# A change to a kernel

A Trainium2 kernel in Tile for eight cores. Each change is traced through the code before it is run; then its result is given, and at the end why.

## The inputs

From the reference program:

~~~python
D_MODEL = 1024
BATCH = 1
SEQ = 512
DEPTH = 1
D_MIX = D_MODEL
D_ATTN = D_MIX // 2
N_ATTN_HEADS = 8
HEAD_DIM = D_ATTN // N_ATTN_HEADS
D_CONV = D_MIX - D_ATTN
CONV_WIDTH = 31
Q_BLOCK = 128
D_IN_PROJ = 3 * D_ATTN + N_ATTN_HEADS + 2 * D_CONV
N_KEYS = 128
N_EXPERTS = N_KEYS * N_KEYS
PEER_HEADS = 8
PEER_QUERY_DIM = 256
PEER_HALF = PEER_QUERY_DIM // 2
PEER_TOPK = 16
PEER_CHUNK = 128
D_PLE = 256
EPS = 1e-6
LN_EPS = 1e-5
kernel_name = "hymba_fox_conformer_peer_layer"
_drawn_inputs = setup_float32
def setup_float32(seed: int = 0) -> dict:
    key = jax.random.key(0)
    ks = jax.random.split(key, 24)
    f32 = jnp.float32
    nrm = lambda k, shape, sc: jax.random.normal(k, shape, f32) * sc
    gain = lambda k, shape: 1.0 + 0.05 * jax.random.normal(k, shape, f32)
    L = DEPTH
    return {
        "x": nrm(ks[0], (BATCH, SEQ, D_MODEL), 1.0),
        "p": nrm(ks[1], (DEPTH, BATCH, SEQ, D_PLE), 1.0),
        "ln_mix": gain(ks[2], (L, D_MODEL)),
        "w_in": nrm(ks[3], (L, D_MODEL, D_IN_PROJ), D_MODEL ** -0.5),
        "b_fgate": 2.0 + 0.5 * jax.random.normal(ks[4], (L, N_ATTN_HEADS), f32),
        "q_norm": gain(ks[5], (L, HEAD_DIM)),
        "k_norm": gain(ks[6], (L, HEAD_DIM)),
        "conv_w": nrm(ks[7], (L, CONV_WIDTH, 1, D_CONV), CONV_WIDTH ** -0.5),
        "conv_b": nrm(ks[8], (L, D_CONV), 0.02),
        "conv_ln_g": gain(ks[9], (L, D_CONV)),
        "conv_ln_b": nrm(ks[10], (L, D_CONV), 0.02),
        "attn_out_norm": gain(ks[11], (L, D_ATTN)),
        "conv_out_norm": gain(ks[12], (L, D_CONV)),
        "w_out": nrm(ks[13], (L, D_MIX, D_MODEL), D_MIX ** -0.5),
        "ln_ffn": gain(ks[14], (L, D_MODEL)),
        "w_peer_q": nrm(ks[15], (L, D_MODEL, PEER_HEADS * PEER_QUERY_DIM), D_MODEL ** -0.5),
        "sub_keys1": nrm(ks[16], (L, N_KEYS, PEER_HALF), PEER_HALF ** -0.5),
        "sub_keys2": nrm(ks[17], (L, N_KEYS, PEER_HALF), PEER_HALF ** -0.5),
        "expert_u": nrm(ks[18], (L, N_EXPERTS, D_MODEL), D_MODEL ** -0.5),
        "expert_v": nrm(ks[19], (L, N_EXPERTS, D_MODEL), PEER_HEADS ** -0.5),
        "ln_pl": gain(ks[20], (L, D_MODEL)),
        "w_pl_gate": nrm(ks[21], (L, D_MODEL, D_MODEL), D_MODEL ** -0.5),
        "w_pl_proj": nrm(ks[22], (L, D_PLE, D_MODEL), D_PLE ** -0.5),
    }
def setup_float32(seed=0):
    import zlib
    import numpy as np
    out = dict(_drawn_inputs(seed))
    spreads = {}
    factors = {'conv_ln_b': 3.472, 'ln_pl': 8.0}
    for name, (base, spread) in spreads.items():
        noise = np.random.default_rng([zlib.crc32(name.encode()), seed]).standard_normal(out[name].shape)
        drawn = base * np.exp(spread * noise) if base else spread * noise
        out[name] = __import__('jax').numpy.asarray(drawn.astype(out[name].dtype))
    for name, factor in factors.items():
        out[name] = (out[name] * factor).astype(out[name].dtype)
    return out
def setup_inputs():
    return {k: jnp.asarray(v).astype(jnp.bfloat16) for k, v in setup_float32(0).items()}
~~~

## The kernel

This version passes the check below. Parts that the changes do not touch are left out, as marked.

~~~python
import numpy as np
import ml_dtypes
import concourse.bass as bass
import concourse.tile as tile
from concourse import mybir
F32 = mybir.dt.float32
BF = mybir.dt.bfloat16
I32 = mybir.dt.int32
AF = mybir.ActivationFunctionType
OP = mybir.AluOpType
AX = mybir.AxisListType
PSUM = bass.MemoryType.PSUM
GROUPS = [list(range(8))]
ALL = ("core_a", "core_b", "hbm")
def input_shard_spec():
    return {
        "b_fgate": (None, ALL),
# ... lines 18 to 20 left out
        "expert_v": (None, ALL, None),
    }
def bc(ap, axis, n):
    u = ap.unsqueeze(axis)
    shape = list(u.shape)
    shape[axis] = n
# ... lines 27 to 33 stand in the diff
    out = outs[0]
    ET = mybir.EngineType
    order = tc.manual_schedule(engines={ET.PE, ET.DVE, ET.Activation, ET.SP})
    order.__enter__()
    S.preload_act_table_set("natural_log_exp_and_others")
    pid = G.partition_id()
    def after(inst, dep):
        tc.add_manual_dep(inst.ins, dep.ins.name,
                          mybir.DependencyInfo(mybir.DependencyClass.Sync, mybir.DependencyReason.DATA), reason="order")
        return inst
    def behind(inst, dep):
        tc.add_manual_dep(inst.ins, dep.ins.name,
                          mybir.DependencyInfo(mybir.DependencyClass.NoSync, mybir.DependencyReason.DATA), reason="order")
# ... lines 47 to 52 stand in the diff
    def t_(shape, dt, name, a=None, b=None):
        a, b = LIFE.get(name, (0, 5)) if a is None else (a, b)
        size = int(np.prod(shape[1:])) * (4 if dt in (F32, I32) else 2)
        size = -(-size // 64) * 64
        off = 0
        for lo, hi in sorted((lo, hi) for lo, hi, pa_, pb_ in placed if pa_ <= b and a <= pb_):
            if off + size <= lo:
                break
            off = max(off, hi)
        placed.append((off, off + size, a, b))
        return sb.tile(list(shape), dt, name=name, offset=off)
    def PA(shape=(128, 512), dt=F32):
        return pa.tile(list(shape), dt, name="pa_t", tag="pa")
    def PB(shape=(128, 512), dt=F32):
        return pb.tile(list(shape), dt, name="pb_t", tag="pb")
# ... lines 68 to 85 left out
    code = np.zeros(NC_, np.int32)
    for a0, na, nb, off in SEGS:
# ... lines 88 to 93 left out
    ci_d = nc.inline_tensor(np.ascontiguousarray(ci), name="cst_i")
    x = ins["x"][0]
    xT = t_((128, 8, 512), BF, "xT")
    def colraw(name, src, n, eng):
        tb = t_((128, n), BF, name + "_b")
        with nc.allow_non_contiguous_dma(reason="gain column"):
            eng.dma_start(tb[:], src.rearrange("(c p) -> p c", p=128))
        return tb
# ... lines 102 to 105 left out
    gmix_b = colraw("gmix", ins["ln_mix"][0], 8, D)
    D.dma_start_transpose(xT[:, :, 0:256], x[0:256, :])
    S.dma_start_transpose(xT[:, :, 256:512], x[256:512, :])
    win = t_((128, 8, 324), BF, "win")
    w_in = ins["w_in"][0].rearrange("(c p) n -> p c n", p=128)
    with nc.allow_non_contiguous_dma(reason="one gate column"):
        G.dma_start(win[:, :, 320:321], w_in[:, :, bass.ds(pid + 1536, 1)])
    for n, base in enumerate([0, 512, 1024, 1544, 2056]):
        G.dma_start(win[:, :, n * 64:(n + 1) * 64], w_in[:, :, bass.ds(pid * 64 + base, 64)])
    cb = t_(cbf.shape, BF, "cb")
    D.dma_start(cb[:], cb_d[:, :])
    ident = cb[:, 0:128]
    neg = cb[:, 128:256]
    selj_t = cb[:, 256:512].rearrange("p (j m) -> p j m", j=4)
# ... lines 120 to 136 stand in the diff
    with nc.allow_non_contiguous_dma(reason="conv bias"):
        cbias_b = t_((64, 1), BF, "cbias_b")
        G.dma_start(cbias_b[:], ins["conv_b"].rearrange("a c -> c a"))
# ... lines 140 to 167 stand in the diff
    G.iota(iotam[:], [[1, 128], [0, 16]], base=0, channel_multiplier=0, allow_small_or_imprecise_dtypes=True)
    wq = t_((128, 8, 2048), BF, "wq")
    wq_d = ins["w_peer_q"][0].rearrange("(c p) n -> p c n", p=128)
    def warm(n):
        wps = PB((128, 512))
        for _ in range(n):
            T.matmul(wps[:], wsc[:, 0:128], wsc[:], start=True, stop=True)
    wsc = t_((128, 512), BF, "wsc")
    V.memset(wsc[:], 0.0)
    warm(20)
    eps6 = t_((128, 1), F32, "eps6")
    V.memset(eps6[:], 1e-6)
    mhalf = t_((128, 1), F32, "mhalf")
    V.memset(mhalf[:], -0.5)
    one = t_((128, 1), F32, "one")
    V.memset(one[:], 1.0)
    uT = t_((128, 544), BF, "uT")
    V.memset(uT[:], 0.0)
    qkn = t_((128, 4, 2, 72), BF, "qkn")
    V.memset(qkn[:, :, 0, 64:67], 1.0)
    lf = t_((128, 2, 4), F32, "lf")
    V.memset(lf[:, 1, :], 0.0)
    gmix = colf("gmix", gmix_b, 8)
    xg = t_((128, 8, 512), BF, "xg")
    xsq = t_((128, 8, 512), BF, "xsq")
    zf = t_((128, 4, 320), F32, "zf")
    sqk = t_((128, 4, 128), F32, "sqk")
    ssk = t_((128, 4, 2), F32, "ssk")
    rs_ps = PB((128, 2, 4))
    def x_half(hf):
        hs = slice(hf * 256, hf * 256 + 256)
# ... lines 199 to 205 stand in the diff
        for c in range(8):
            T.matmul(rs_ps[:, 0, i:i + 1], xsq[:, c, i * 128:(i + 1) * 128], ones_b[:, 0:1], start=(c == 0), stop=(c == 7))
    def z_mm(i):
        zp = PA((128, 320))
        for c in range(8):
            T.matmul(zp[:], xg[:, c, i * 128:(i + 1) * 128], win[:, c, 0:320], start=(c == 0), stop=(c == 7))
        return zp
    def z_out(i, zp):
        S.activation(sqk[:, i, :], zp[:, 0:128], AF.Square)
        S.activation(zf[:, i, :], zp[:], AF.Copy)
    def z_red(i):
        V.tensor_reduce(ssk[:, i, :], sqk[:, i, :].rearrange("p (a d) -> p a d", a=2), AX.X, OP.add)
    x_half(0)
# ... lines 219 to 232 stand in the diff
    sums(2)
    sums(3)
    z2 = z_mm(2)
    z3 = z_mm(3)
    warm(4)
# ... lines 238 to 243 stand in the diff
    r = t_((128, 4), F32, "r")
    S.activation(r[:], ms[:], AF.Ln)
    S.activation(r[:], r[:], AF.Exp, scale=-0.5)
    epq = t_((128, 4), F32, "epq")
    V.tensor_scalar(epq[:], ms[:], 64e-6, None, OP.mult)
    fl = t_((128, 4), F32, "fl")
    V.tensor_tensor(fl[:], rs_ps[:, 1, :], r[:], OP.mult)
    V.tensor_scalar(fl[:], fl[:], bff[:, 0:1], None, OP.add)
    fa = t_((128, 4), F32, "fa")
    V.scalar_tensor_tensor(fa[:], fl[:], -1.0, fl[:], OP.mult, OP.min)
    S.activation(fa[:], fa[:], AF.Exp)
    S.activation(fa[:], fa[:], AF.Ln, bias=one[:])
    z_out(2, z2)
# ... lines 257 to 262 stand in the diff
        V.tensor_tensor(lf[:, 1, i:i + 1], lf[:, 1, i - 1:i], lf[:, 0, i - 1:i], OP.add)
# ... lines 264 to 269 stand in the diff
    S.activation(ssk[:], ssk[:], AF.Ln, scale=1.0 / 64)
    S.activation(ssk[:], ssk[:], AF.Exp, scale=-0.5)
    V.tensor_tensor(ag[:, 2:4, :], zf[:, 2:4, 192:320], bc(r[:, 2:4], 2, 128), OP.mult)
    eg = t_((128, 4, 64), F32, "eg")
    V.tensor_scalar(eg[:], ag[:, :, 64:128], -1.0, 40.0, OP.mult, OP.min)
    S.activation(eg[:], eg[:], AF.Exp)
    S.activation(eg[:], eg[:], AF.Ln, bias=one[:])
    S.activation(eg[:], eg[:], AF.Exp, scale=-1.0)
    Fn = t_((128, 4), F32, "Fn")
    qt0 = t_((128, 4, 64), F32, "qt0")
    zqk = zf[:, :, 0:128].rearrange("p i (a d) -> p i a d", a=2)
    V.tensor_scalar(Fn[:], F_ps[:], -1.0, None, OP.mult)
    V.tensor_tensor(qt0[:], zqk[:, :, 0, :], bc(ssk[:, :, 0], 2, 64), OP.mult)
# ... lines 283 to 287 left out
    ud = t_((128, 4, 2, 64), BF, "ud")
# ... lines 289 to 292 left out
    qaT = t_((67, 512), BF, "qaT")
    kaT = t_((67, 512), BF, "kaT")
# ... lines 295 to 306 left out
    vn = t_((128, 4, 64), BF, "vn")
    ysa = t_((128, 4, 64), BF, "ysa")
    ysc = t_((128, 4, 64), BF, "ysc")
    pes = [t_((128, 512), BF, "pe%d" % i) for i in range(4)]
    pTs = [t_((128, 512), BF, "pT%d" % i) for i in range(4)]
    nm = t_((128, 4), F32, "nm")
    sm = t_((128, 4), F32, "sm")
    rc = t_((128, 4), F32, "rc")
    cps = PA((64, 512))
    def conv(m0, m1):
        for m in range(m0, m1):
            T.matmul(cps[:], dw[:, m, :], uT[:, 2 * m:2 * m + 512], start=(m == 0), stop=(m == 15))
    sps = {}
    def a_s(i):
        W = (i + 1) * 128
        sp = PA((128, 512))
        T.matmul(sp[:, 0:W], qaT[:, i * 128:(i + 1) * 128], kaT[:, 0:W], start=True, stop=False)
        T.matmul(sp[:, W - 128:W], ident, neg, start=False, stop=True)
        V.tensor_reduce(nm[:, i:i + 1], sp[:, 0:W], AX.X, OP.max, negate=True)
        S.activation(pes[i][:, 0:W], sp[:, 0:W], AF.Exp, bias=nm[:, i:i + 1], accum_out=sm[:, i:i + 1])
    def a_t(i):
        tp = PB((128, 512), BF)
        for kb in range(i + 1):
            T.transpose(tp[:, kb * 128:(kb + 1) * 128], pes[i][:, kb * 128:(kb + 1) * 128], ident)
        V.tensor_copy(pTs[i][:, 0:(i + 1) * 128], tp[:, 0:(i + 1) * 128])
    def a_v(i):
        op = PB((128, 64))
        for kb in range(i + 1):
            T.matmul(op[:], pTs[i][:, kb * 128:(kb + 1) * 128], vn[:, kb, :], start=(kb == 0), stop=(kb == i))
        sps[i] = op
# ... lines 337 to 365 stand in the diff
            (recv,) = cc.sems
            inc = cc.remote_dma_broadcast_einops(dst, src, remote_sem=recv, **kw)
            cc.wait_inc(recv, inc, acquire=[dst])
    yrc = t_((128, 4, 64), BF, "yrc")
    exch(yrc[:].rearrange("p i c -> p (i c)"), ysc[:].rearrange("p i c -> p (i c)"), "e1c", rearrange="R (S j) c -> S (R j) c")
    a_v(2)
    a_o(2)
    a_t(3)
    a_v(3)
    a_o(3)
    yra = t_((128, 4, 64), BF, "yra")
    exch(yra[:].rearrange("p i c -> p (i c)"), ysa[:].rearrange("p i c -> p (i c)"), "e1a", rearrange="R (S j) c -> S (R j) c")
# ... lines 378 to 391 stand in the diff
    stp = PB((128, 2, 4))
    T.matmul(stp[:].rearrange("p a i -> p (a i)"), selm, st[:].rearrange("p a i -> p (a i)"), start=True, stop=True)
    mo = t_((128, 2, 4), F32, "mo")
    V.tensor_scalar(mo[:], stp[:], 1.0 / 512, None, OP.mult)
    rv = t_((128, 4), F32, "rv")
    mu2 = t_((128, 4), F32, "mu2")
    V.tensor_tensor(mu2[:], mo[:, 1, :], mo[:, 1, :], OP.mult)
    V.tensor_tensor(mu2[:], mo[:, 0, :], mu2[:], OP.subtract)
    V.tensor_scalar(rv[:], mu2[:], 0.0, 1e-5, OP.max, OP.add)
    S.activation(rv[:], rv[:], AF.Ln)
    S.activation(rv[:], rv[:], AF.Exp, scale=-0.5)
    t0 = t_((128, 4, 64), F32, "t0")
    V.tensor_tensor(t0[:], yrc[:], bc(mo[:, 1, :], 2, 64), OP.subtract)
# ... lines 405 to 408 left out
    e0 = t_((128, 4, 64), F32, "e0")
# ... lines 410 to 413 left out
    s1 = t_((128, 4), F32, "s1")
# ... lines 415 to 418 left out
    ra = t_((128, 4), F32, "ra")
# ... lines 420 to 423 left out
    yn = t_((128, 4, 128), BF, "yn")
    ta = t_((128, 4, 64), F32, "ta")
    V.tensor_tensor(ta[:], yra[:], bc(ra[:], 2, 64), OP.mult)
    s2 = t_((128, 4), F32, "s2")
# ... lines 428 to 431 left out
    rcv = t_((128, 4), F32, "rcv")
    S.activation(rcv[:], sp2[:], AF.Ln, bias=eps6[:], scale=1.0 / 512)
    S.activation(rcv[:], rcv[:], AF.Exp, scale=-0.5)
    V.tensor_tensor(t0[:], t0[:], bc(gains[:, 1, :], 1, 4), OP.mult)
    V.tensor_tensor(yn[:, :, 0:64], ta[:], bc(gains[:, 0, :], 1, 4), OP.mult)
    V.tensor_tensor(yn[:, :, 64:128], t0[:], bc(rcv[:], 2, 64), OP.mult)
    yT = t_((128, 8, 4, 16), BF, "yT")
    tp = PB((128, 4, 128), BF)
    for i in range(4):
        T.transpose(tp[:, i, :], yn[:, i, :], ident)
    V.tensor_copy(yT[:].rearrange("p r i j -> p i r j"), tp[:].rearrange("p i (r j) -> p i r j", r=8))
    for n in range(8):
        for R in range(8):
            T.matmul(hp[:, n, :], wo[:, R, n * 128:(n + 1) * 128], yT[:, R, :, :].rearrange("p i j -> p (i j)"),
# ... lines 446 to 454 stand in the diff
    gffn = colf("gffn", gffn_b, 8)
    gpl = colf("gpl", gpl_b, 8)
    hg = t_((128, 8, 64), F32, "hg")
    V.tensor_tensor(hg[:], hp[:], bc(gffn[:], 2, 64), OP.mult)
    h_nat(0, 3)
    ssp = PB((128, 64))
    for n in range(8):
        T.matmul(ssp[:], ones_b, hsq[:, n, :], start=(n == 0), stop=(n == 7))
    h_nat(3, 8)
    rb = t_((128, 64), F32, "rb")
    S.activation(rb[:], ssp[:], AF.Ln, bias=eps6[:], scale=1.0 / 1024)
    S.activation(rb[:], rb[:], AF.Exp, scale=-0.5)
    S.preload_act_table_set("gelu_apprx_tanh_and_others")
    xn = t_((128, 8, 64), BF, "xn")
    V.tensor_tensor(xn[:], hg[:], bc(rb[:], 1, 8), OP.mult)
    V.tensor_copy(hT[:], hp[:])
# ... lines 471 to 477 stand in the diff
    for i in range(2, 4):
        D.dma_start_transpose(UT[:, :, i * 512:(i + 1) * 512], eu[i * 512:(i + 1) * 512, :])
    qT = t_((128, 2, 2, 8, 32), BF, "qT")
    for hh in range(2):
        qp = PB((128, 8, 64))
        for m in range(8):
            col = (hh * 8 + m) * 128
            for c in range(8):
                T.matmul(qp[:, m, :], wq[:, c, col:col + 128], xn[:, c, :], start=(c == 0), stop=(c == 7))
        for f in range(2):
            dstv = qT[:, f, :, hh * 4:(hh + 1) * 4, :].rearrange("p a h t -> p h a t")
# ... lines 489 to 493 left out
    vv = t_((128, 16, 1024), BF, "vv")
# ... lines 495 to 497 left out
    wp = t_((128, 2, 1024), BF, "wp")
    D.dma_start(wp[:], ins["w_pl_proj"][0].rearrange("(c p) n -> p c n", p=128))
    wg = t_((128, 8, 1024), BF, "wg")
    D.dma_start(wg[:], ins["w_pl_gate"][0].rearrange("(c p) n -> p c n", p=128))
    ha = t_((128, 16, 4, 8, 16), BF, "ha")
    def u_block(e):
        up = PA((128, 8, 64))
        for c in range(8):
            T.matmul(up[:], UT[:, c, e * 128:(e + 1) * 128], xall[:, :, c, :], start=(c == 0), stop=(c == 7))
        S.activation(ha[:, e, :, :, :], up[:].rearrange("p r (i j) -> p i r j", i=4), AF.Gelu_apprx_tanh)
    s_all = []
    for a in range(2):
        s_ps = PB((128, 2, 2, 128))
        for f in range(2):
            for rr in range(2):
                T.matmul(s_ps[:, f, rr, :], qT[:, f, a, 4 * rr:4 * rr + 4, :].rearrange("p h t -> p (h t)"),
# ... lines 514 to 573 stand in the diff
        V.reciprocal(zs[:], zs[:])
        V.tensor_tensor(val[:, 2, :].rearrange("p (r k) -> p r k", r=2), eg2[:], bc(zs[:], 2, 16), OP.mult)
        vT = wk.tile([128, 3, 32], BF, name="vT")
        V.transpose(vT[:].rearrange("p n k -> p (n k)"), val[:].rearrange("p n k -> p (n k)"))
        return vT
    galls = []
    def g_chunk(a, vT, ch, gsend):
        ts = slice(ch * 16, ch * 16 + 16)
        p1 = wk.tile([128, 128, 16], BF, name="p1")
        p2 = wk.tile([128, 128, 16], BF, name="p2")
        V.tensor_tensor(p2[:], iotam[:], bc(vT[:, 1, ts], 1, 128), OP.is_equal)
        V.tensor_tensor(p1[:], iotam[:], bc(vT[:, 0, ts], 1, 128), OP.is_equal)
        V.tensor_tensor(p1[:], p1[:], bc(vT[:, 2, ts], 1, 128), OP.mult)
        for q4 in range(4):
            gp = PB((128, 4, 128))
            for tt in range(4):
                k = q4 * 4 + tt
                T.matmul(gp[:, tt, :], p2[:, :, k], p1[:, :, k], start=True, stop=True)
            t0_ = ch * 16 + q4 * 4
            S.activation(gsend[:, :, :, t0_:t0_ + 4].rearrange("p c i t -> p t (c i)"), gp[:], AF.Copy)
    def g_send(a, gsend):
        gall = t_((128, 8, 16, 32), BF, "gall%d" % a)
        exch(gall[:].rearrange("p r i t -> p r (i t)"), gsend[:].rearrange("p s i t -> p s (i t)"), "e3%d" % a,
             rearrange="R p S f -> S p R f")
        galls.append(gall)
    def mul_tile(j):
        g = galls[j // 2][:].rearrange("p r e (i j) -> p i e r j", i=2)[:, j % 2]
# ... lines 601 to 619 stand in the diff
            T.matmul(ps0[:], lw, vv[:, e, 0:512], start=(e == 0), stop=(e == 15))
            T.matmul(ps1[:], lw, vv[:, e, 512:1024], start=(e == 0), stop=(e == 15))
# ... lines 622 to 628 stand in the diff
    u_block(2)
    vT0 = topk_b(*tk0)
    for e in range(3, 8):
        u_block(e)
    g_chunk(0, vT0, 0, gsends[0])
    u_block(8)
    u_block(9)
    g_chunk(0, vT0, 1, gsends[0])
    g_send(0, gsends[0])
    tk1 = topk_a(1)
    u_block(10)
    u_block(11)
    vT1 = topk_b(*tk1)
    u_block(12)
    u_block(13)
# ... lines 644 to 721 stand in the diff
~~~

## The check

Each version is built for the chip and then run in the instruction-level simulator with its race detector on. The run must end, and the outputs must be finite and agree with the reference within bounds. A version can fail by a data race, a semaphore race, a deadlock, NaN or inf, wrong values, a read of memory that it has not written, or a refusal by the build. The simulator fills memory that was never written with NaN and refuses most reads of bytes that still belong to an earlier tile. Tile gives a tile its slot at its first write; tiles of one tag take their slots in the order in which the code first writes them, while other ready work may be reordered; a deadlock over slots is found when the kernel is built. The race detector takes semaphore waits and drains, with what follows from them, as order. Queue order serves between TensorE's matmuls and transposes, except in the row-tile case below; on another engine it does not order a compute instruction's write after an earlier compute instruction's read, whatever the distance. It also counts as data races, when nothing orders them, two engines on one PSUM bank and 32-partition quadrant, reads included; two matmuls from different row tiles of one tiling mode into one bank and quadrant; and two Pool instructions in which different Q7 cores both read or both write the same 16 partitions, the cores being counted from each operand's start partition. A wait on an engine's compute instruction covers its earlier compute instructions. Most reads of SBUF or PSUM bytes last written under another tensor's name are refused, padding included.

## Change 1, to the kernel above

~~~diff
--- before.py
+++ after.py
@@ -27,7 +27,7 @@
     return u.to_broadcast(shape)
 SEGS = [(0, 1, 16, 0), (1, 1, 8, 16), (2, 2, 5, 24), (4, 4, 3, 34), (8, 8, 1, 46)]
 NC_ = 54
-LIFE = {'gmix_b': (0, 0), 'gmix': (0, 0), 'qkg': (0, 0), 'bfg': (0, 0), 'cwb': (0, 0), 'cbias_b': (0, 0), 'cbias': (0, 0), 'xT': (0, 0), 'win': (0, 0), 'xsq': (0, 0), 'zf': (0, 0), 'ms': (0, 0), 'r': (0, 0), 'sqk': (0, 0), 'ssk': (0, 0), 'epq': (0, 0), 'qkn': (0, 0), 'qt0': (0, 0), 'qkgain': (0, 0), 'vn': (0, 0), 'fl': (0, 0), 'bff': (0, 0), 'fa': (0, 0), 'lf': (0, 0), 'Fn': (0, 0), 'ag': (0, 0), 'eg': (0, 0), 'ud': (0, 0), 'qaT': (0, 0), 'kaT': (0, 0), 'uT': (0, 0), 'cwf': (0, 0), 'dw': (0, 0), 'cvT': (0, 0), 'ysend': (0, 1), 'gains': (0, 1), 'yrecv': (1, 1), 'sq': (1, 1), 'st': (1, 1), 'mo': (1, 1), 'ra': (1, 1), 'mu2': (1, 1), 'yn': (1, 1), 't0': (1, 1), 'e0': (1, 1), 'ta': (1, 1), 's2': (1, 1), 'rcv': (1, 1), 'hsq': (1, 1), 'rb': (1, 1), 'hg': (1, 1), 'wo': (0, 1), 'xo': (0, 1), 'po': (0, 4), 'wp': (2, 4), 'yT': (1, 1), 'pT2': (0, 0), 'xn': (1, 1.5), 'wq': (0, 1.5), 'UT': (0, 3), 'xall': (1, 3), 'k12T': (0, 5), 'qT': (1.5, 5), 'iotam': (0, 5), 'iota_i': (0, 5), 'cit': (0, 5), 'ha': (2, 5), 'vv': (2, 5), 'wg': (2, 5), 'precv': (3.5, 5), 'oall': (5, 5), 'h2p': (3.5, 5), 'h2T': (3.5, 5), 'h2g': (3.5, 5), 'h2s': (3.5, 5), 'r2': (3.5, 5), 'th': (3.5, 5), 'osend': (3.5, 5), 'hT': (1, 5), 'hnat': (1, 5), 'pph': (1, 5), 'xg': (0, 0), 'gsend0': (2, 4), 'gsend1': (4, 4), 'gall0': (2.5, 4), 'gall1': (4, 5), 'pe0': (0, 0), 'pe1': (0, 0), 'pe2': (0, 0), 'pe3': (0, 0), 'pT0': (0, 0), 'pT1': (0, 0), 'pT2_': (0, 0), 'pT3': (0, 0), 'nm': (0, 0), 'sm': (0, 0), 'rc': (0, 0), 'sqc': (1, 1), 'sqa': (1, 1), 'rv': (1, 1), 's1': (1, 1), 'ysa': (0, 1), 'ysc': (0, 1), 'yrc': (1, 1), 'yra': (1, 1), 'arrived': (1, 5), 'ppT': (4, 4)}
+LIFE = {'gmix_b': (0, 0), 'gmix': (0, 0), 'qkg': (0, 0), 'bfg': (0, 0), 'cwb': (0, 0), 'cbias_b': (0, 0), 'cbias': (0, 0), 'xT': (0, 0), 'win': (0, 0), 'xsq': (0, 0), 'zf': (0, 0), 'ms': (0, 0), 'r': (0, 0), 'sqk': (0, 0), 'ssk': (0, 0), 'epq': (0, 0), 'qkn': (0, 0), 'qt0': (0, 0), 'qkgain': (0, 0), 'vn': (0, 0), 'fl': (0, 0), 'bff': (0, 0), 'fa': (0, 0), 'lf': (0, 0), 'Fn': (0, 0), 'ag': (0, 0), 'eg': (0, 0), 'ud': (0, 0), 'qaT': (0, 0), 'kaT': (0, 0), 'uT': (0, 0), 'cwf': (0, 0), 'dw': (0, 0), 'cvT': (0, 0), 'ysend': (0, 1), 'gains': (0, 1), 'yrecv': (1, 1), 'sq': (1, 1), 'st': (1, 1), 'mo': (1, 1), 'ra': (1, 1), 'mu2': (1, 1), 'yn': (1, 1), 't0': (1, 1), 'e0': (1, 1), 'ta': (1, 1), 's2': (1, 1), 'rcv': (1, 1), 'hsq': (1, 1), 'rb': (1, 1), 'hg': (1, 1), 'wo': (0, 1), 'xo': (0, 1), 'po': (0, 4), 'wp': (2, 4), 'yT': (1, 1), 'pT2': (0, 0), 'xn': (1, 1.5), 'wq': (0, 1.5), 'UT': (0, 3), 'xall': (1, 3), 'k12T': (0, 5), 'qT': (1.5, 5), 'iotam': (0, 5), 'iota_i': (0, 5), 'cit': (0, 5), 'ha': (2, 5), 'vv': (2, 5), 'wg': (2, 5), 'precv': (3.5, 5), 'oall': (5, 5), 'h2p': (3.5, 5), 'h2T': (3.5, 5), 'h2g': (3.5, 5), 'h2s': (3.5, 5), 'r2': (3.5, 5), 'th': (3.5, 5), 'osend': (3.5, 5), 'hT': (1, 5), 'hnat': (1, 5), 'pph': (1, 5), 'xg': (0, 0), 'gsend0': (2, 4), 'gsend1': (2, 4), 'gall0': (2, 4), 'gall1': (2, 5), 'pe0': (0, 0), 'pe1': (0, 0), 'pe2': (0, 0), 'pe3': (0, 0), 'pT0': (0, 0), 'pT1': (0, 0), 'pT2_': (0, 0), 'pT3': (0, 0), 'nm': (0, 0), 'sm': (0, 0), 'rc': (0, 0), 'sqc': (1, 1), 'sqa': (1, 1), 'rv': (1, 1), 's1': (1, 1), 'ysa': (0, 1), 'ysc': (0, 1), 'yrc': (1, 1), 'yra': (1, 1), 'arrived': (1, 5), 'ppT': (4, 4), 'oall0': (4.5, 5), 'oall1': (4.5, 5)}
 def kernel(tc: tile.TileContext, ins: dict, outs: list) -> None:
     nc = tc.nc
     V, S, G, T, D = nc.vector, nc.scalar, nc.gpsimd, nc.tensor, nc.sync
@@ -47,6 +47,7 @@
         return inst
     sb = tc.alloc_tile_pool(name="sb", bufs=1)
     wk = tc.alloc_tile_pool(name="wk", bufs=2)
+    wk1 = tc.alloc_tile_pool(name="wk1", bufs=1)
     pa = tc.alloc_tile_pool(name="pa", bufs=4, space=PSUM)
     pb = tc.alloc_tile_pool(name="pb", bufs=4, space=PSUM)
     placed = []
@@ -120,17 +121,17 @@
     iota16 = cb[:, 512:768].rearrange("p (j k) -> p j k", j=16)
     ones_b = cb[:, 768:896]
     i2s = cb[:, 896:960]
+    bfg = t_((128, 1), BF, "bfg")
+    G.dma_start(bfg[:], ins["b_fgate"][0].partition_broadcast(128))
+    qkg = t_((128, 2, 64), BF, "qkg")
+    G.dma_start(qkg[:, 0, :], ins["q_norm"][0].partition_broadcast(128))
+    G.dma_start(qkg[:, 1, :], ins["k_norm"][0].partition_broadcast(128))
     cwb = t_((128, 16), BF, "cwb")
     G.memset(cwb[:], 0.0)
     cw_d = ins["conv_w"][0, :, 0, :]
     with nc.allow_non_contiguous_dma(reason="conv taps"):
         G.dma_start(cwb[0:64, :], cw_d[0:31:2, :].rearrange("w c -> c w"))
         G.dma_start(cwb[64:128, 0:15], cw_d[1:31:2, :].rearrange("w c -> c w"))
-    bfg = t_((128, 1), BF, "bfg")
-    G.dma_start(bfg[:], ins["b_fgate"][0].partition_broadcast(128))
-    qkg = t_((128, 2, 64), BF, "qkg")
-    G.dma_start(qkg[:, 0, :], ins["q_norm"][0].partition_broadcast(128))
-    G.dma_start(qkg[:, 1, :], ins["k_norm"][0].partition_broadcast(128))
     cft = t_(cf.shape, F32, "cft")
     G.dma_start(cft[:], cf_d[:, :])
     tri, ones_f, selm = cft[:, 0:128], cft[:, 128:256], cft[:, 256:384]
@@ -140,28 +141,12 @@
     xo = t_((64, 1024), BF, "xo")
     po = t_((64, 256), BF, "po")
     pin = ins["p"][0, 0]
-    for j in range(4):
-        G.dma_start(xo[j * 16:(j + 1) * 16, :], x[bass.ds(pid * 16 + j * 128, 16), :])
-    for j in range(4):
-        G.dma_start(po[j * 16:(j + 1) * 16, :], pin[bass.ds(pid * 16 + j * 128, 16), :])
+    for i in range(4):
+        G.dma_start(xo[i * 16:(i + 1) * 16, :], x[bass.ds(pid * 16 + i * 128, 16), :])
+        G.dma_start(po[i * 16:(i + 1) * 16, :], pin[bass.ds(pid * 16 + i * 128, 16), :])
     UT = t_((128, 8, 2048), BF, "UT")
     eu = ins["expert_u"][0]
     k12T = t_((128, 2, 128), BF, "k12T")
-    for i in range(2):
-        D.dma_start_transpose(UT[:, :, i * 512:(i + 1) * 512], eu[i * 512:(i + 1) * 512, :])
-    D.dma_start_transpose(k12T[:, 0:1, :], ins["sub_keys1"][0])
-    D.dma_start_transpose(k12T[:, 1:2, :], ins["sub_keys2"][0])
-    gains = t_((128, 4, 64), BF, "gains")
-    for n, nm in enumerate(["attn_out_norm", "conv_out_norm", "conv_ln_g", "conv_ln_b"]):
-        D.dma_start(gains[:, n, :], bc(ins[nm][0].rearrange("(r c) -> r c", r=8), 1, 16))
-    wo = t_((128, 8, 1024), BF, "wo")
-    w_out = ins["w_out"][0]
-    D.dma_start(wo[0:64, :, :], w_out[0:512, :].rearrange("(r p) n -> p r n", p=64))
-    D.dma_start(wo[64:128, :, :], w_out[512:1024, :].rearrange("(r p) n -> p r n", p=64))
-    gffn_b = colraw("gffn", ins["ln_ffn"][0], 8, D)
-    gpl_b = colraw("gpl", ins["ln_pl"][0], 8, D)
-    cit = t_((128, 2 * NC_), I32, "cit")
-    D.dma_start(cit[:], ci_d[:, :])
     iota_i = t_((128, 4, 128), I32, "iota_i")
     G.iota(iota_i[:], [[0, 4], [1, 128]], base=0, channel_multiplier=0)
     iotam = t_((128, 128, 16), BF, "iotam")
@@ -199,7 +184,7 @@
         for c in range(8):
             V.tensor_scalar(xg[:, c, hs], xT[:, c, hs], gmix[:, c:c + 1], None, OP.mult)
         S.activation(xsq[:, 0:5, hs], xT[:, 0:5, hs], AF.Square)
-        V.tensor_tensor(xsq[:, 5:8, hs], xT[:, 5:8, hs], xT[:, 5:8, hs], OP.mult)
+        return V.tensor_tensor(xsq[:, 5:8, hs], xT[:, 5:8, hs], xT[:, 5:8, hs], OP.mult)
     def sums(i):
         for c in range(8):
             T.matmul(rs_ps[:, 1, i:i + 1], xg[:, c, i * 128:(i + 1) * 128], win[:, c, 320:321], start=(c == 0), stop=(c == 7))
@@ -219,14 +204,26 @@
     sums(0)
     sums(1)
     warm(8)
-    x_half(1)
+    x_done = x_half(1)
+    for i in range(2):
+        d = D.dma_start_transpose(UT[:, :, i * 512:(i + 1) * 512], eu[i * 512:(i + 1) * 512, :])
+        if i == 0:
+            after(d, x_done)
+    D.dma_start_transpose(k12T[:, 0:1, :], ins["sub_keys1"][0])
+    D.dma_start_transpose(k12T[:, 1:2, :], ins["sub_keys2"][0])
+    gains = t_((128, 4, 64), BF, "gains")
+    for n, nm in enumerate(["attn_out_norm", "conv_out_norm", "conv_ln_g", "conv_ln_b"]):
+        D.dma_start(gains[:, n, :], bc(ins[nm][0].rearrange("(r c) -> r c", r=8), 1, 16))
+    wo = t_((128, 8, 1024), BF, "wo")
+    w_out = ins["w_out"][0]
+    D.dma_start(wo[0:64, :, :], w_out[0:512, :].rearrange("(r p) n -> p r n", p=64))
+    D.dma_start(wo[64:128, :, :], w_out[512:1024, :].rearrange("(r p) n -> p r n", p=64))
+    gffn_b = colraw("gffn", ins["ln_ffn"][0], 8, D)
+    gpl_b = colraw("gpl", ins["ln_pl"][0], 8, D)
+    cit = t_((128, 2 * NC_), I32, "cit")
+    D.dma_start(cit[:], ci_d[:, :])
     bff = t_((128, 1), F32, "bff")
     V.tensor_copy(bff[:], bfg[:])
-    qkgain = t_((128, 64), F32, "qkgain")
-    V.tensor_tensor(qkgain[:], qkg[:, 0, :], qkg[:, 1, :], OP.mult)
-    V.tensor_scalar(qkgain[:], qkgain[:], 0.125, None, OP.mult)
-    dw = t_((128, 16, 64), BF, "dw")
-    V.tensor_tensor(dw[:], bc(i2s, 1, 16), bc(cwb[:], 2, 64), OP.mult)
     cbias = t_((64, 1), F32, "cbias")
     z0 = z_mm(0)
     z1 = z_mm(1)
@@ -238,6 +235,9 @@
     z_out(0, z0)
     z_out(1, z1)
     z_red(0)
+    qkgain = t_((128, 64), F32, "qkgain")
+    V.tensor_tensor(qkgain[:], qkg[:, 0, :], qkg[:, 1, :], OP.mult)
+    V.tensor_scalar(qkgain[:], qkgain[:], 0.125, None, OP.mult)
     z_red(1)
     ms = t_((128, 4), F32, "ms")
     V.tensor_scalar(ms[:], rs_ps[:, 0, :], 1.0 / 1024, 1e-6, OP.mult, OP.add)
@@ -257,6 +257,8 @@
     z_out(3, z3)
     ag = t_((128, 4, 128), F32, "ag")
     V.tensor_scalar(fl[:], fl[:], 0.0, None, OP.min)
+    dw = t_((128, 16, 64), BF, "dw")
+    V.tensor_tensor(dw[:], bc(i2s, 1, 16), bc(cwb[:], 2, 64), OP.mult)
     V.tensor_tensor(ag[:, 0:2, :], zf[:, 0:2, 192:320], bc(r[:, 0:2], 2, 128), OP.mult)
     V.tensor_tensor(lf[:, 0, :], fl[:], fa[:], OP.subtract)
     for i in range(1, 4):
@@ -264,6 +266,7 @@
     F_ps = PB((128, 4))
     T.matmul(F_ps[:], tri, lf[:, 0, :], start=True, stop=False)
     T.matmul(F_ps[:], ones_f, lf[:, 1, :], start=False, stop=True)
+    warm(4)
     z_red(2)
     z_red(3)
     V.tensor_tensor(ssk[:], ssk[:], bc(epq[:], 2, 2), OP.add)
@@ -337,29 +340,28 @@
     def a_o(i):
         V.reciprocal(rc[:, i:i + 1], sm[:, i:i + 1])
         V.tensor_scalar(ysa[:, i, :], sps[i][:], rc[:, i:i + 1], None, OP.mult)
-    conv(0, 2)
+    conv(0, 4)
     a_s(0)
-    conv(2, 4)
+    conv(4, 8)
     a_s(1)
-    conv(4, 8)
+    conv(8, 12)
     V.tensor_copy(cbias[:], cbias_b[:])
     V.tensor_tensor(vn[:], zf[:, :, 128:192], bc(r[:], 2, 64), OP.mult)
     a_t(0)
+    conv(12, 16)
     a_s(2)
-    conv(8, 12)
-    a_t(1)
-    conv(12, 16)
     cvT = t_((64, 512), BF, "cvT")
     S.activation(cvT[:], cps[:], AF.Identity, bias=cbias[:])
+    a_t(1)
     a_v(0)
-    a_o(0)
-    a_s(3)
-    a_t(2)
-    a_v(1)
     tc_ = PB((128, 4, 64), BF)
     for i in range(4):
         T.transpose(tc_[:, i, :], cvT[:, i * 128:(i + 1) * 128], ident[0:64, 0:64])
     V.tensor_copy(ysc[:], tc_[:])
+    a_s(3)
+    a_o(0)
+    a_v(1)
+    a_t(2)
     a_o(1)
     def exch(dst, src, stream, **kw):
         with tc.collective(replica_groups=GROUPS, shared_outs=[dst], sems=1, stream=stream) as cc:
@@ -378,14 +380,16 @@
     hp = PA((128, 8, 64))
     for n in range(8):
         T.matmul(hp[:, n, :], xo[:, n * 128:(n + 1) * 128], ident[0:64, 0:64], start=(n == 0), stop=False)
-    hn_ps = PA((128, 512))
-    for half in range(2):
-        T.matmul(hn_ps[half * 64:half * 64 + 64, :], ident[0:64, 0:64], xo[:, half * 512:(half + 1) * 512], start=True, stop=False)
+    hn_ps = PA((128, 2, 256))
+    for g in range(2):
+        for q in range(4):
+            T.matmul(hn_ps[32 * q:32 * q + 32, g, :], ident[0:64, 32 * g:32 * g + 32], xo[:, q * 256:(q + 1) * 256],
+                     start=(g == 0), stop=False)
     sqc = t_((128, 4, 64), F32, "sqc")
     sqa = t_((128, 4, 64), F32, "sqa")
     first = S.activation(sqc[:], yrc[:], AF.Square)
     wq_loads = [D.dma_start(wq[:, i:i + 1, :], wq_d[:, i:i + 1, :]) for i in range(8)]
-    after(wq_loads[0], first)
+    after(wq_loads[1], first)
     st = t_((128, 2, 4), F32, "st")
     V.tensor_reduce(st[:, 1, :], yrc[:], AX.X, OP.add)
     V.tensor_reduce(st[:, 0, :], sqc[:], AX.X, OP.add)
@@ -446,9 +450,10 @@
                      start=False, stop=(R == 7 and n == 7))
     def h_nat(r0, r1):
         for R in range(r0, r1):
-            for half in range(2):
-                T.matmul(hn_ps[half * 64:half * 64 + 64, :], yT[:, R, :, :].rearrange("p i j -> p (i j)"),
-                         wo[:, R, half * 512:(half + 1) * 512], start=False, stop=(R == 7))
+            for g in range(2):
+                for q in range(4):
+                    T.matmul(hn_ps[32 * q:32 * q + 32, g, :], yT[:, R, 2 * g:2 * g + 2, :].rearrange("p i j -> p (i j)"),
+                             wo[:, R, q * 256:(q + 1) * 256], start=False, stop=(R == 7 and g == 1))
     hT = t_((128, 8, 64), F32, "hT")
     hsq = t_((128, 8, 64), BF, "hsq")
     S.activation(hsq[:], hp[:], AF.Square)
@@ -471,7 +476,7 @@
     xall = t_((128, 8, 8, 64), BF, "xall")
     exch(xall[:].rearrange("p r c t -> p r (c t)"), xn[:].rearrange("p c t -> p (c t)"), "e2",
          repeat="R p f -> S p R f")
-    hnat = t_((128, 512), F32, "hnat")
+    hnat = t_((128, 2, 256), F32, "hnat")
     V.tensor_copy(hnat[:], hn_ps[:])
     arrived = t_((1, 256), BF, "arrived")
     D.dma_start(arrived[:], xall[0:1, 0, 0:4, :])
@@ -514,60 +519,62 @@
                          k12T[:, f, :], start=True, stop=True)
         s_all.append(s_ps)
     def topk_a(a):
-        spk = wk.tile([128, 2, 2, 128], I32, name="spk")
-        s_ps = s_all[a]
-        V.scalar_tensor_tensor(spk[:].rearrange("p f r k -> p (f r k)"),
-                               s_ps[:].bitcast(I32).rearrange("p f r k -> p (f r k)"), ~127,
+        spk = wk1.tile([128, 4, 128], I32, name="spk")
+        V.scalar_tensor_tensor(spk[:].rearrange("p f k -> p (f k)"),
+                               s_all[a][:].bitcast(I32).rearrange("p f r k -> p (f r k)"), ~127,
                                iota_i[:].rearrange("p r k -> p (r k)"), OP.bitwise_and, OP.bitwise_or)
         spf = spk[:].bitcast(F32)
-        v12 = wk.tile([128, 2, 2, 16], F32, name="v12")
-        for f in range(2):
-            for rr in range(2):
-                V.max(v12[:, f, rr, 0:8], spf[:, f, rr, :])
-                sr = wk.tile([128, 128], F32, name="sr")
-                V.match_replace(sr[:], v12[:, f, rr, 0:8], spf[:, f, rr, :], -3e38)
-                V.max(v12[:, f, rr, 8:16], sr[:])
+        v12 = wk.tile([128, 4, 16], F32, name="v12")
+        sr = wk1.tile([128, 4, 128], F32, name="sr")
+        for b in range(4):
+            V.max(v12[:, b, 0:8], spf[:, b, :])
+        for b in range(4):
+            V.match_replace(sr[:, b, :], v12[:, b, 0:8], spf[:, b, :], -3e38)
+        for b in range(4):
+            V.max(v12[:, b, 8:16], sr[:, b, :])
+        ii = wk.tile([128, 4, 16], I32, name="ii")
+        ib = wk.tile([128, 4, 16], BF, name="ib")
         cand = wk.tile([128, 2, NC_], F32, name="cand")
-        for a0, na, nb, off in SEGS:
+        for n, (a0, na, nb, off) in enumerate(SEGS):
             V.tensor_tensor(cand[:, :, off:off + na * nb].rearrange("p r (a b) -> p r a b", a=na),
-                            bc(v12[:, 0, :, a0:a0 + na], 3, nb), bc(v12[:, 1, :, 0:nb], 2, na), OP.add)
+                            bc(v12[:, 0:2, a0:a0 + na], 3, nb), bc(v12[:, 2:4, 0:nb], 2, na), OP.add)
+            if n == 0:
+                V.tensor_scalar(ii[:], v12[:].bitcast(I32), 127, None, OP.bitwise_and)
+        V.tensor_copy(ib[:], ii[:])
         candp = wk.tile([128, 2, NC_], I32, name="candp")
         V.scalar_tensor_tensor(candp[:].rearrange("p r k -> p (r k)"),
                                cand[:].bitcast(I32).rearrange("p r k -> p (r k)"), ~255,
                                cit[:], OP.bitwise_and, OP.bitwise_or)
         cpf = candp[:].bitcast(F32)
         kk = wk.tile([128, 2, 16], F32, name="kk")
+        cr = wk.tile([128, 2, NC_], F32, name="cr")
         for rr in range(2):
             V.max(kk[:, rr, 0:8], cpf[:, rr, :])
-            cr = wk.tile([128, NC_], F32, name="cr")
-            V.match_replace(cr[:], kk[:, rr, 0:8], cpf[:, rr, :], -3e38)
-            V.max(kk[:, rr, 8:16], cr[:])
+        for rr in range(2):
+            V.match_replace(cr[:, rr, :], kk[:, rr, 0:8], cpf[:, rr, :], -3e38)
+        for rr in range(2):
+            V.max(kk[:, rr, 8:16], cr[:, rr, :])
         eg2 = wk.tile([128, 2, 16], F32, name="eg2")
-        V.tensor_tensor(eg2[:], kk[:], bc(kk[:, :, 0], 2, 16), OP.subtract)
-        return v12, kk, eg2
-    def topk_b(v12, kk, eg2):
-        S.activation(eg2[:], eg2[:], AF.Tanh, scale=0.5)
-        ii = wk.tile([128, 2, 2, 16], I32, name="ii")
-        V.tensor_scalar(ii[:], v12[:].bitcast(I32), 127, None, OP.bitwise_and)
-        ib = wk.tile([128, 2, 2, 16], BF, name="ib")
-        V.tensor_copy(ib[:], ii[:])
         abi = wk.tile([128, 2, 32], I32, name="abi")
         kki = kk[:].bitcast(I32).rearrange("p r k -> p (r k)")
         V.tensor_scalar(abi[:, 0, :], kki, 4, 15, OP.logical_shift_right, OP.bitwise_and)
         V.tensor_scalar(abi[:, 1, :], kki, 15, None, OP.bitwise_and)
-        abb = wk.tile([128, 2, 32], BF, name="abb")
-        V.tensor_copy(abb[:], abi[:])
+        V.tensor_tensor(eg2[:], kk[:], bc(kk[:, :, 0], 2, 16), OP.subtract)
+        abb = wk.tile([128, 4, 16], BF, name="abb")
+        V.tensor_copy(abb[:], abi[:].rearrange("p f (r k) -> p (f r) k", r=2))
+        return ib, abb, eg2
+    def topk_b(ib, abb, eg2):
+        S.activation(eg2[:], eg2[:], AF.Tanh, scale=0.5)
         val = wk.tile([128, 3, 32], BF, name="val")
-        for f in range(2):
-            oh = wk.tile([128, 2, 16, 16], BF, name="oh")
-            V.tensor_tensor(oh[:], bc(abb[:, f, :].rearrange("p (r k) -> p r k", r=2), 2, 16), bc(iota16, 1, 2), OP.is_equal)
-            oh2 = wk.tile([128, 2, 16, 16], BF, name="oh2")
-            V.tensor_tensor(oh2[:], oh[:], bc(ib[:, f, :, :], 3, 16), OP.mult)
-            with nc.allow_low_precision("exact small integers"):
-                V.tensor_reduce(val[:, f, :].rearrange("p (r k) -> p r k", r=2), oh2[:].rearrange("p r j k -> p r k j"), AX.X, OP.add)
+        oh = wk1.tile([128, 4, 16, 16], BF, name="oh")
+        V.tensor_tensor(oh[:], bc(abb[:], 2, 16), bc(iota16, 1, 4), OP.is_equal)
         den = wk.tile([128, 2, 16], F32, name="den")
         V.tensor_scalar(den[:], eg2[:], -1.0, 1.0, OP.mult, OP.add)
+        oh2 = wk1.tile([128, 4, 16, 16], BF, name="oh2")
+        V.tensor_tensor(oh2[:], oh[:], bc(ib[:], 3, 16), OP.mult)
         V.reciprocal(den[:], den[:])
+        with nc.allow_low_precision("exact small integers"):
+            V.tensor_reduce(val[:, 0:2, :].rearrange("p f (r k) -> p (f r) k", r=2), oh2[:].rearrange("p b j k -> p b k j"), AX.X, OP.add)
         V.scalar_tensor_tensor(eg2[:], eg2[:], 1.0, den[:], OP.add, OP.mult)
         zs = wk.tile([128, 2], F32, name="zs")
         V.tensor_reduce(zs[:], eg2[:], AX.X, OP.add)
@@ -601,19 +608,18 @@
         for e0_ in (0, 8):
             V.tensor_tensor(ha[:, e0_:e0_ + 8, j, :, :], ha[:, e0_:e0_ + 8, j, :, :], g[:, e0_:e0_ + 8], OP.mult)
     precv = t_((128, 4, 1024), BF, "precv")
-    def v_tile(j, split=False):
+    def v_half(j, half):
+        c = half * 512
+        psend = t_((128, 512), BF, "psendh%d" % half, 4.5, 5)
+        ps = PA((128, 512))
+        for e in range(16):
+            T.matmul(ps[:], ha[:, e, j, :, :].rearrange("p r j -> p (r j)"), vv[:, e, c:c + 512],
+                     start=(e == 0), stop=(e == 15))
+        S.activation(psend[:, 0:256], ps[:, 0:256], AF.Copy)
+        V.tensor_copy(psend[:, 256:512], ps[:, 256:512])
+        exch(precv[:, j, c:c + 512], psend[:], "r%d%d" % (j, half), rearrange="R (S j) f -> S (R j) f")
+    def v_tile(j):
         psend = wk.tile([128, 1024], BF, name="psend")
-        if split:
-            for half in range(2):
-                ps = PA((128, 512))
-                for e in range(16):
-                    T.matmul(ps[:], ha[:, e, j, :, :].rearrange("p r j -> p (r j)"), vv[:, e, half * 512:(half + 1) * 512],
-                             start=(e == 0), stop=(e == 15))
-                c = half * 512
-                S.activation(psend[:, c:c + 256], ps[:, 0:256], AF.Copy)
-                V.tensor_copy(psend[:, c + 256:c + 512], ps[:, 256:512])
-                exch(precv[:, j, c:c + 512], psend[:, c:c + 512], "r%d%d" % (j, half), rearrange="R (S j) f -> S (R j) f")
-            return
         ps0, ps1 = PA((128, 512)), PA((128, 512))
         for e in range(16):
             lw = ha[:, e, j, :, :].rearrange("p r j -> p (r j)")
@@ -622,7 +628,7 @@
         S.activation(psend[:, 0:512], ps0[:], AF.Copy)
         V.tensor_copy(psend[:, 512:1024], ps1[:])
         exch(precv[:, j, :], psend[:], "r%d" % j, rearrange="R (S j) f -> S (R j) f")
-    gsends = [t_((128, 8, 16, 32), BF, "gsend%d" % a) for a in range(2)]
+    gsends = [t_((128, 8, 16, 32), BF, "gsend0")] * 2
     tk0 = topk_a(0)
     u_block(0)
     u_block(1)
@@ -644,78 +650,88 @@
     u_block(14)
     g_chunk(1, vT1, 0, gsends[1])
     u_block(15)
+    g_chunk(1, vT1, 1, gsends[1])
+    g_send(1, gsends[1])
     mul_tile(0)
     mul_tile(1)
-    g_chunk(1, vT1, 1, gsends[1])
-    g_send(1, gsends[1])
     v_tile(0)
     ppT = t_((128, 2, 64), BF, "ppT")
     tp = PB((128, 2, 64), BF)
     for c in range(2):
         T.transpose(tp[:, c, :], po[:, c * 128:(c + 1) * 128], ident[0:64, 0:64])
     V.tensor_copy(ppT[:], tp[:])
-    pph = t_((128, 512), F32, "pph")
-    ppp = PB((128, 512))
+    mul_tile(2)
+    mul_tile(3)
+    v_tile(1)
+    pph = t_((128, 2, 256), F32, "pph")
+    ppp = PB((128, 2, 256))
     for c in range(2):
-        for half in range(2):
-            sl = slice(half * 64, half * 64 + 64)
-            T.matmul(ppp[sl, :], ppT[:, c, :], wp[:, c, half * 512:(half + 1) * 512], start=(c == 0), stop=(c == 1))
+        for g in range(2):
+            for q in range(4):
+                T.matmul(ppp[32 * q:32 * q + 32, g, :], ppT[:, c, 32 * g:32 * g + 32], wp[:, c, q * 256:(q + 1) * 256],
+                         start=(c == 0 and g == 0), stop=(c == 1 and g == 1))
     V.tensor_scalar(pph[:], ppp[:], 0.5, None, OP.mult)
     V.tensor_tensor(hnat[:], hnat[:], pph[:], OP.add)
-    v_tile(1)
-    mul_tile(2)
-    mul_tile(3)
+    ov = out[0].rearrange("(i r j) (q n) -> i q j r n", i=4, r=8, q=4)
+    def tail_a(g):
+        sl = slice(32 * g, 32 * g + 32)
+        pTp = PB((128, 8, 32))
+        for i in range(2):
+            j = 2 * g + i
+            for n in range(8):
+                T.matmul(pTp[:, n, i * 16:(i + 1) * 16], precv[:, j, n * 128:(n + 1) * 128],
+                         selj_t[:, j, j * 16:(j + 1) * 16], start=True, stop=True)
+        pnat = PB((128, 256))
+        for i in range(2):
+            j = 2 * g + i
+            for q in range(4):
+                T.matmul(pnat[32 * q:32 * q + 32, :], selj_t[:, j, sl], precv[:, j, q * 256:(q + 1) * 256],
+                         start=(i == 0), stop=(i == 1))
+        h2T = t_((128, 8, 32), F32, "h2T%d" % g, 4.5, 5)
+        h2g = t_((128, 8, 32), BF, "h2g%d" % g, 4.5, 5)
+        h2s = t_((128, 8, 32), BF, "h2s%d" % g, 4.5, 5)
+        V.tensor_tensor(h2T[:], hT[:, :, sl], pTp[:], OP.add)
+        S.activation(h2s[:], h2T[:], AF.Square)
+        V.tensor_tensor(h2g[:], h2T[:], bc(gpl[:], 2, 32), OP.mult)
+        h2p = t_((128, 256), F32, "h2p%d" % g, 4.5, 5)
+        V.tensor_tensor(h2p[:], hnat[:, g, :], pnat[:], OP.add)
+        return h2g, h2s, h2p
+    def tail_b(g, h2g, h2s, h2p, engs):
+        gps = PB((128, 256))
+        ss2 = PB((128, 1))
+        def gate(n0, n1):
+            for n in range(n0, n1):
+                for q in range(4):
+                    T.matmul(gps[32 * q:32 * q + 32, :], h2g[:, n, :], wg[:, n, q * 256:(q + 1) * 256],
+                             start=(n == 0), stop=(n == 7))
+        gate(0, 4)
+        for n in range(8):
+            for q in range(4):
+                T.matmul(ss2[32 * q:32 * q + 32, :], h2s[:, n, :], ones_b[:, 0:1], start=(n == 0), stop=(n == 7))
+        gate(4, 8)
+        r2 = wk.tile([128, 1], F32, name="r2")
+        V.tensor_scalar(r2[:], ss2[:], 4.0 / 1024, 4e-6, OP.mult, OP.add)
+        G.tensor_tensor(r2[:], r2[:], mhalf[:], OP.pow)
+        th = t_((128, 256), F32, "th%d" % g, 4.5, 5)
+        S.activation(th[:], gps[:], AF.Tanh, scale=r2[:])
+        V.tensor_tensor(th[:], th[:], pph[:, g, :], OP.mult)
+        osend = t_((128, 256), BF, "osend%d" % g, 4.5, 5)
+        V.tensor_tensor(osend[:], th[:], h2p[:], OP.add)
+        oall = t_((128, 8, 256), BF, "oall%d" % g)
+        exch(oall[:], osend[:], "e4%d" % g, repeat="R p f -> S p R f")
+        n = 0
+        for i in range(2):
+            for q in range(4):
+                p0 = q * 32 + i * 16
+                engs[n % len(engs)].dma_start(ov[2 * g + i, q], oall[p0:p0 + 16, :, :])
+                n += 1
     v_tile(2)
-    v_tile(3, split=True)
-    h2T = t_((128, 8, 64), F32, "h2T")
-    h2g = t_((128, 8, 64), BF, "h2g")
-    h2s = t_((128, 8, 2, 64), BF, "h2s")
-    pnat = PB((128, 512))
-    def natural(j):
-        for half in range(2):
-            T.matmul(pnat[half * 64:half * 64 + 64, :], selj_t[:, j, :], precv[:, j, half * 512:(half + 1) * 512],
-                     start=(j == 0), stop=(j == 3))
-    for js in ((0, 1, 2), (3,)):
-        c0, n_ = js[0] * 16, len(js) * 16
-        cs = slice(c0, c0 + n_)
-        pTp = PB((128, 8, n_))
-        for j in js:
-            for n in range(8):
-                T.matmul(pTp[:, n, j * 16 - c0:j * 16 - c0 + 16], precv[:, j, n * 128:(n + 1) * 128],
-                         selj_t[:, j, j * 16:(j + 1) * 16], start=True, stop=True)
-        V.tensor_tensor(h2T[:, :, cs], hT[:, :, cs], pTp[:], OP.add)
-        V.tensor_tensor(h2g[:, :, cs], h2T[:, :, cs], bc(gpl[:], 2, n_), OP.mult)
-        S.activation(h2s[:, :, :, cs], bc(h2T[:, :, cs], 2, 2), AF.Square)
-        if js[0] == 0:
-            for j in js:
-                natural(j)
-            warm(2)
-    ss2 = PB((128, 1))
-    for n in range(8):
-        T.matmul(ss2[:], h2s[:, n, :, :].rearrange("p a t -> p (a t)"), ones_b[:, 0:1], start=(n == 0), stop=(n == 7))
-    r2 = t_((128, 1), F32, "r2")
-    V.tensor_scalar(r2[:], ss2[:], 4.0 / 1024, 4e-6, OP.mult, OP.add)
-    G.tensor_tensor(r2[:], r2[:], mhalf[:], OP.pow)
-    gps = PA((128, 512))
-    for n in range(8):
-        for half in range(2):
-            T.matmul(gps[half * 64:half * 64 + 64, :], h2g[:, n, :], wg[:, n, half * 512:(half + 1) * 512],
-                     start=(n == 0), stop=(n == 7))
-    natural(3)
-    h2p = t_((128, 512), F32, "h2p")
-    V.tensor_tensor(h2p[:], hnat[:], pnat[:], OP.add)
-    th = t_((128, 512), F32, "th")
-    S.activation(th[:], gps[:], AF.Tanh, scale=r2[:])
-    V.tensor_tensor(th[:], th[:], pph[:], OP.mult)
-    osend = t_((128, 512), BF, "osend")
-    V.tensor_tensor(osend[:], th[:], h2p[:], OP.add)
-    oall = t_((128, 8, 512), BF, "oall")
-    exch(oall[:], osend[:], "e4", repeat="R p f -> S p R f")
-    ov = out[0].rearrange("(i r j) n -> i r j n", i=4, r=8)
-    for half in range(2):
-        for i in range(4):
-            p0 = half * 64 + i * 16
-            D.dma_start(ov[i, :, :, half * 512:(half + 1) * 512].rearrange("r j n -> j r n"), oall[p0:p0 + 16, :, :])
+    f0 = tail_a(0)
+    v_half(3, 0)
+    tail_b(0, *f0, (D,))
+    v_half(3, 1)
+    f1 = tail_a(1)
+    tail_b(1, *f1, (D, S))
     order.__exit__(None, None, None)
-    for p in (pb, pa, wk, sb):
+    for p in (pb, pa, wk1, wk, sb):
         p.release()
~~~

### Trace

1. The hunks in order.
 - `LIFE`: `gsend1`, `gall0`, `gall1` ranges; new `oall0`/`oall1` at (4.5, 5).
 - `wk1`: one-buffer SBUF pool.
 - `bfg`/`qkg` loads go before `cwb`; `xo`/`po` loads interleave.
 - `UT`, `k12T`, `gains`, `wo`, `gffn`, `gpl`, `cit` loads on SP go after `x_half(1)`, the first tied to `x_done`.
 - `qkgain` and `dw` come later; an extra `warm(4)` follows `F_ps`.
 - Attention order changes.
 - `hn_ps`, `hnat`, `pph` become (128, 2, 256), four 32-column tiles. `after` moves to `wq_loads[1]`.
 - The top-k is batched over b = 2f+r, using `wk1`.
 - `v_half` gets its own `psendh` tiles; both `gsends` are one tile; `mul_tile` moves.
 - The tail is split into two groups g, with `oall0`/`oall1`.

2. Moved loads. Does anything read them before they are written? `gains`, `wo`, `gffn_b`, `gpl_b` are read in the mixing section, `k12T` and `cit` in the top-k, `UT` in `u_block`. All come later in the text. `x_done` is the VectorE multiply returned by `x_half(1)`; it needs `xT`, whose SP and ScalarE transposes come earlier in the queues, and the VectorE instructions ahead of it need `gmix`, whose `gmix_b` is loaded earlier on SP. SP therefore waits on nothing behind itself. The string `nm` left by the loop is overwritten by `nm = t_((128, 4), F32, "nm")` before `a_s`. `qkg` is loaded before `qkgain`. `dw` is written before `conv(0, 4)`, and `cwb` is cleared and loaded before that.

3. `wq_loads[0]` now has no tie. Could it land on live bytes? `wq` lives (0, 1.5), and the allocator gives it no range shared with a phase-0 or phase-1 tile. The tie was an ordering one; eight separate slices are written and the reads in `qp` follow by data dependence.

4. PSUM tags, extra warm. The `pb` order is wps, `rs_ps`, wps, wps, `F_ps`, wps. The sixth tile needs a slot of the first four; warm tiles have no reader, and `rs_ps` ends with `fl`, which needs only `r`, itself from `ms`. None of those waits for the extra warm. Closed.

5. Attention order. `pa`: `cps`, sp0, sp1, sp2 fill four; sp3 comes after `cvT` is queued, and sp0 is finished by ScalarE's first `Exp`. PE order is conv 0-3, s0, conv 4-7, s1, conv 8-11, t0, conv 12-15, s2, t1, v0, the `tc_` transposes, s3, v1, t2. VectorE order is nm0, nm1, `cbias`, `vn`, copy pT0, nm2, copy pT1, `ysc`, nm3, o0, copy pT2, o1. Is there a cycle? The pT1 copy waits on t1, which waits on ScalarE's second `Exp`, which needs nm1, earlier. `ysc` waits on `cvT`, behind the third `Exp`, which needs nm2, earlier than `ysc`. `pb`: tp0, tp1, op0, `tc_`; op1 takes tp0's slot after the pT0 copy; tp2 takes tp1's. op0 is kept until o0, which needs only sm0 and v0. No cycle.

6. `hn_ps` bits. For g=0, q=0..3 `start` is true: each clears its bank × quadrant and sets columns 0-255. For g=1, `start` is false and columns 256-511 have clear bits, so the matmul overwrites, as the Trainium skill's PSUM page states for disjoint columns. `h_nat` then adds at R=0..7. Partition 32q+t at column group g holds token 32g+t: `ident[0:64, 32*g:32*g+32]` picks xo rows 32g+t and `yT[:, R, 2*g:2*g+2, :]` flattens to 32 tokens in the same order. Row start is 0 throughout, so no pair of different row tiles meets in the bank. The tensor engine page of the Trainium skill allows output starts 0/32/64/96.
 `ppp` has order c, g, q with `start=(c == 0 and g == 0)`: first trip clears, (c=0, g=1) overwrites, c=1 adds. Right.

7. Top-k batch. b=0,1 are f=0 with r=0,1; b=2,3 are f=1. `cand` uses `v12[:, 0:2, ...]` broadcast to [128, 2, na, nb] and `v12[:, 2:4, 0:nb]` likewise. First segment 1×16 at 0, middle 2×5 at 24, last 8×1 at 46, ending at 54. `abi[:, f, (r k)]` viewed as `p (f r) k` has strides 16, so the merge is valid and b matches `ib`. `oh` is [128, 4, 16(j), 16(k)]; `oh2` multiplies by `bc(ib[:], 3, 16)`, indexed by j; the reduce over j gives [128, 4, 16] and goes to `val[:, 0:2, :]` in the same (f r) order, inside `allow_low_precision`. `eg2` is written in `topk_a` before the tanh. All `wk1` users are on VectorE in text order, so a single buffer of `spk`, `sr`, `oh`, `oh2` frees before the second pass.

8. One `gsend0`. `g_chunk(1, vT1, 0, ...)` overwrites it on ScalarE while `g_send(0)` may be reading. Is that ordered? The DMA read is of the same tile, and Tile tracks the write-after-read; ScalarE waits for that send. The send needs peers' `gall0`, whose space is not tied to later ScalarE work: `gall0` (2, 4) shares space only with ranges ended before 2. Every peer's ready signal can come. `gall1` (2, 5) is likewise disjoint from `UT`, where the earlier range allowed sharing. `galls` has both entries before `mul_tile(0)`, and j//2 gives 0,0,1,1.

9. Space. New phase 2 load: `gall0` and `gall1`, 8 KiB each; `gsend1` is gone. Phase 2 stays near 150 KiB of fixed tiles plus roughly 30 KiB of `wk`/`wk1`, far under 208 KiB. The phase-4.5 tiles are 2×(1024+512+512+1024+1024+512+4096)+2048 = 19456 bytes, and `gall0`, `gsend0`, `wp` alone give 20 KiB back, besides what `UT` leaves.

10. Are phase-4.5 tiles over something still to be read? Their first writes are in `tail_a(0)`, after `v_tile(2)`. `gall0` ends at `mul_tile(1)`, `wp` and `ppT` at `ppp`, `po` at its transposes, `gsend0` at the second send: all earlier. `gpl`, `wg`, `hT`, `pph`, `hnat`, `precv` last to 5. No slot cycle.

11. `tail_a(g)`. `pTp` writes 16 columns per (n, i), all 32 filled, each `start=True` on disjoint columns that never accumulate. `pnat`: i=0 starts in each quadrant, i=1 adds; `selj_t[:, j, sl]` covers j*16 for j=2g, 2g+1. g=0 needs r0 and r1, already sent; g=1 needs r2, r30, r31, all issued before it. Remote writes to `precv[:, 3, ...]` touch bytes disjoint from rows 0 and 1.

12. `tail_b(g)`. `gps` and `ss2` are separate tiles, hence banks, so the split gate chain keeps its bits. `ss2` fills four quadrants. `r2` on Pool reads SBUF only. `pb` frees `pTp`/`pnat` by VectorE adds placed ahead on its queue. `oall` partition 32q+16i+j from sender R goes to `ov[2*g+i, q]`, shaped [16, 8, 256], token (2g+i)*128+R*16+j, columns q*256 onward. All eight DMAs per g are issued, covering the output. ScalarE's output DMAs are last on its queue.

13. Weighing. No fault was found. The riskiest new access is the ScalarE rewrite of the shared `gsend0` behind a remote send, closed by its being one tracked tile in `gsends = [t_(...)] * 2`; next are the single-start banks of `hn_ps` and `ppp`, closed by `start=(g == 0)` and `start=(c == 0 and g == 0)`. The forecast is a pass.

Verdict before the run: it passes the check (chance of passing: 77 in 100).

### Result

The version passed the check.

## Why change 1 passed

A near version read memory that it had not written, or went out of bounds:

~~~text
concourse.bass_interp.WorkerFailure: Worker process crashed during simulation: 1 (exit code 1), 2 (exit code 1), 3 (exit code 1), 4 (exit code 1), 5 (exit code 1), 6 (exit code 1), 7 (exit code 1), 8 (exit code 1)
Worker 1 raised ValueError: xo_141: access pattern [[16384, 4], [1, 16384]] at element offset 0, with 2-byte elements, spans bytes [0, 32768) of each partition, counted from the tensor's first byte there, but the tensor's bytes there are [0, 2048). On trn2 a run past the end does not wrap into the next partition: it lands on whatever is allocated after the tensor in the same one. Keep the access inside the tensor, or allocate one tensor that covers the whole range
[cut]
~~~

From that version to this one:

~~~diff
--- before.py
+++ after.py
@@ -142,6 +142,7 @@
     po = t_((64, 256), BF, "po")
     pin = ins["p"][0, 0]
-    G.dma_start(xo[:].rearrange("(i j) n -> i j n", i=4), x.rearrange("(i p) n -> i p n", p=128)[:, bass.ds(pid * 16, 16), :])
-    G.dma_start(po[:].rearrange("(i j) n -> i j n", i=4), pin.rearrange("(i p) n -> i p n", p=128)[:, bass.ds(pid * 16, 16), :])
+    for i in range(4):
+        G.dma_start(xo[i * 16:(i + 1) * 16, :], x[bass.ds(pid * 16 + i * 128, 16), :])
+        G.dma_start(po[i * 16:(i + 1) * 16, :], pin[bass.ds(pid * 16 + i * 128, 16), :])
     UT = t_((128, 8, 2048), BF, "UT")
     eu = ins["expert_u"][0]
~~~

The place easiest to break is the pair of strided loads into `xo` and `po`: the source reads four token blocks 128 rows apart, the destination four blocks of 16 partitions. The kept form is `G.dma_start(xo[i * 16:(i + 1) * 16, :], x[bass.ds(pid * 16 + i * 128, 16), :])`. Each destination starts at partition 16i, steps one row in dim 0 over 16 partitions, and takes 1024 elements, 2048 bytes, inside each. The four trips fill partitions 0 to 63.

The near version wrote one DMA to `xo[:].rearrange("(i j) n -> i j n", i=4)`. Its pattern is `[[16384, 4], [1, 16384]]`: dim 0 steps 16 rows of 1024 elements, and the j rows merge into a run of 16384 elements, 32768 bytes, in a partition where `xo` has 2048. The message refuses that.

The message states that a run past the end does not wrap into the next partition. The Trainium skill's DMA page gives the rule behind it: the partition comes from dim 0 alone, and later steps run on inside that partition. The message names only `xo`; the `po` line has the same form, its refusal not run. The earlier passing kernel was protected by the same four-trip slices; change 1 renames the index and interleaves the two loads.

On a chip. No chip run of this version is shown, and a pass in the simulator leaves that open.

The trace in hindsight. The forecast was right, but the trace never tested the load lines: step 1 only notes "`xo`/`po` loads interleave", and no later step takes them up. Steps 6, 8 and 11 to 12 carried the verdict on the other risks.

Step 8 is false where it says `gall0` "shares space only with ranges ended before 2". The allocator's test `pa_ <= b and a <= pb_` lets tiles placed at (4.5, 5), such as `psendh0` or `oall0`, lie over `gall0` (2, 4) too. Step 10 covers that reuse, but its "Their first writes are in `tail_a(0)`" holds only for `h2T0`, `h2g0`, `h2s0` and `h2p0`. The `psendh` tiles are first written in `v_half`, `th`, `osend` and `oall` in `tail_b`, and the group-1 tiles in the second calls. All of these come later in the text, so the step's conclusion stands.

Step 3's "an ordering one" rests on the `reason="order"` in `after`; what the old tie was meant to gain is not stated in the code. Step 9's 150 and 30 KiB are estimates. The pass settles, in the build and the simulator, the `gsend0` rewrite, the space and the slots.

To carry over. When several DMAs into partition blocks are rewritten or merged, write out each SBUF-side pattern: dim 0 must carry all the partitions, and the later dims must stay within one partition's row of the tile.
